# Two decoder layers: gated convolution, then paged differential attention, each with feed-forward

A Trainium2 kernel in Tile, and a series of changes to it. Each change is traced through the code, then its result is given.

Layer 0 mixes tokens with a gated convolution and layer 1 with attention over paged sample caches and prompt tokens; each is followed by a SiLU-gated feed-forward block. Many matrix products split fp32 operands into `hi` and `lo` parts and add three TensorE passes in PSUM. `InPhase` forms input projections from seven products of weight combinations and the activation combinations `xh` and `xl`. `OutPhase` works through groups of 128-row tiles, adds the residual in `ln_prompt`, normalizes, and queues transposes in `side`, which later loops pop between matmuls. Tile orders engines and slot reuse; the code's own order fixes when each queued step is emitted and which tile takes the next slot of a tag.

## The inputs

The reference program's inputs, by name, type and shape:

~~~text
x_prompt: float32 [1, 1024, 1024]
x_sample: float32 [8, 8, 1024]
state_conv: float32 [8, 2, 1024]
cache_k: float32 [160, 128, 16, 64]
cache_v: float32 [160, 128, 8, 128]
page_table: int32 [8, 16]
w_conv_in: float32 [1024, 3072]
w_conv: float32 [3, 1024]
w_conv_out: float32 [1024, 1024]
w_qkv: float32 [1024, 3072]
lambda_q1: float32 [64]
lambda_k1: float32 [64]
lambda_q2: float32 [64]
lambda_k2: float32 [64]
subln_g: float32 [128]
w_attn_out: float32 [1024, 1024]
ln_mix_g: float32 [2, 1024]
ln_mix_b: float32 [2, 1024]
w_ffn_in: float32 [2, 1024, 5632]
w_ffn_out: float32 [2, 2816, 1024]
ln_ffn_g: float32 [2, 1024]
ln_ffn_b: float32 [2, 1024]
~~~

## The kernel

This version passes the check below. Parts that the changes do not touch are left out, as marked.

~~~python
import math
from contextlib import ExitStack
from itertools import chain, cycle
import concourse.bass as bass
import concourse.tile as tile
from concourse import mybir
from concourse._compat import with_exitstack
F32 = mybir.dt.float32
F32R = mybir.dt.float32r
BF16 = mybir.dt.bfloat16
I32 = mybir.dt.int32
AF = mybir.ActivationFunctionType
ALU = mybir.AluOpType
AX = mybir.AxisListType
PSUM = bass.MemoryType.PSUM
P = 128
D = 1024
KT = D // P
NS = 64
NP = 1024
NT = NS + NP
CH = ((0, 32), (32, 32), (64, 240), (304, 272), (576, 240), (816, 272))
HALF = NT // 2
CW = HALF // 2
TT = (0,) + tuple(NS + P * i for i in range(NP // P))
F = 2816
FT = F // P
NSEQ = 8
DS = 8
NPAGE = 16
NH = 8
NPOOL = 160
SK = NPAGE * P
ALPHA = 4.0 ** 0.25
SCALE = 0.125
EPS = 1e-5
LAM_INIT = 0.8 - 0.6 * math.exp(-0.3)
PAIRED = ((0, 4, 1), (5, 2, 6), (3, 7))
PLAIN = ((0, 1, 2), (3, 4, 5), (6, 7))
B11, B21, B22, X1, X3, X2, X4 = range(7)
@with_exitstack
def decoder_kernel(ctx: ExitStack, tc: tile.TileContext, i_: dict, o_: dict):
    nc = tc.nc
    PE, ACT, DVE, POOL, SP = nc.tensor, nc.scalar, nc.vector, nc.gpsimd, nc.sync
    cst = ctx.enter_context(tc.tile_pool(name="cst", bufs=1))
    rawp = ctx.enter_context(tc.tile_pool(name="rawp", bufs=3))
    wsp = ctx.enter_context(tc.tile_pool(name="wsp", bufs=7))
    sml = ctx.enter_context(tc.tile_pool(name="sml", bufs=4))
    hp = ctx.enter_context(tc.tile_pool(name="hp", bufs=2, reuse_waits="tile"))
    drp = ctx.enter_context(tc.tile_pool(name="drp", bufs=1, space=bass.MemoryType.DRAM))
    ident = cst.tile([P, P], F32, name="ident")
    mhalf = cst.tile([P, 1], F32, name="mhalf")
    POOL.memset(mhalf, -0.5)
    gbT = cst.tile([P, 2, 2, KT], F32, name="gbT")
    q_dram = drp.tile([NP, D], F32, name="q_dram")
    z_dram = [drp.tile([P, NT], F32, name=f"z_dram{f}") for f in range(KT)]
    h_dram = [[drp.tile([P, NT], F32, name=f"h_dram{n}_{f}") for f in range(FT)] for n in range(2)]
    a_dram = [drp.tile([P, NT], F32, name=f"a_dram{f}") for f in range(KT)]
    x_dram = [[drp.tile([P, D], F32, name=f"x_dram{n}_{t}") for t in range(8)] for n in range(3)]
    s_dram = [drp.tile([P, 512], F32, name=f"s_dram{n}") for n in range(3)]
    def fv(ap):
        return ap.bitcast(F32)
    def split_to(hi, lo, src, eng=None):
        ACT.copy(hi, src)
        (eng or DVE).tensor_tensor(lo, src, fv(hi), op=ALU.subtract)
    def load_split(src, width=D, eng=None, sub=None, lo_raw=False):
        raw = rawp.tile([P, width], F32, name="raw", tag="raw")
        (eng or SP).dma_start(raw, src)
        hi = wsp.tile([P, width], F32R, name="whi", tag="w")
        lp, tag = (rawp, "raw") if lo_raw else (wsp, "w")
        lo = lp.tile([P, width], F32R, name="wlo", tag=tag)
        if sub is POOL:
            ACT.copy(hi, raw)
            for cs in (slice(0, width // 2), slice(width // 2, width)):
                POOL.tensor_tensor(lo[:, cs], raw[:, cs], fv(hi[:, cs]), op=ALU.subtract)
        else:
            split_to(hi, lo, raw, sub)
        return hi, lo, raw
    def passes(ah, al, bh, bl):
        return ((ah, bh), (ah, bl), (al, bh))
    def rstd_of(src, scale, bias):
        t = sml.tile([P, 1], F32, name="rs_t", tag="rs_t")
        n = src.shape[0]
        POOL.tensor_scalar(t[:n], src, scale, bias, op0=ALU.mult, op1=ALU.add)
        r = sml.tile([P, 1], F32, name="rs_r", tag="rs_r")
        POOL.tensor_tensor(r[:n], t[:n], mhalf[:n], op=ALU.pow)
        return r
    def fold(dst, src, eng=SP):
        for half in range(2):
            eng.dma_start(dst(half), src(half))
    class Combos:
        def __init__(self, pool):
            self.h = pool.tile([P, 7, 4, HALF], F32R, name="xh")
            self.l = pool.tile([P, 7, 4, HALF], F32R, name="xl")
        def put(self, n, cs, src, m=1):
            if m == 1:
                hi, lo = self.h[:, n, :, cs], self.l[:, n, :, cs]
            else:
                hi, lo = self.h[:, n:n + m, :, cs], self.l[:, n:n + m, :, cs]
            split_to(hi, lo, src)
        def pair(self, psum, x1, x2, q, gb):
            cs = slice(32 + q * P, 32 + q * P + P)
            def turned(k0):
                ps = psum.tile([P, 2, 512], F32, name="ptr", tag="b")
                out = []
                for n, x in enumerate((x1, x2)):
                    b = scp.tile([P, 4, P], F32, name="xb", tag="sc")
                    for k in range(4):
                        PE.transpose(ps[:, n, k * P:k * P + P], x[:, (k0 + k) * P:(k0 + k + 1) * P], ident)
                    for k in range(4):
                        ACT.activation(b[:, k, :], ps[:, n, k * P:k * P + P], AF.Identity,
                                       scale=gb[:, 0, k0 + k:k0 + k + 1], bias=gb[:, 1, k0 + k:k0 + k + 1])
                    out.append(b)
                return out
# ... lines 115 to 129 left out
        def sample(self, ps):
# ... lines 131 to 133 left out
            sc = scp.tile([P, 4, 4, 32], F32, name="scs", tag="sc")
# ... lines 135 to 147 left out
    class Weights:
        def __init__(self, src1, src2, eng=None, sub=None):
            self.src, self.eng, self.sub = (src1, src2), eng, sub
            self.done = {}
        def raw(self, n):
            if n not in self.done:
                t = rawp.tile([P, D], F32, name="raw", tag="raw")
                if self.eng:
                    for cs in (slice(0, 512), slice(512, D)):
                        self.eng.dma_start(t[:, cs], self.src[n][:, cs])
                else:
                    SP.dma_start(t, self.src[n])
                self.done[n] = t
            return self.done[n]
        def make(self, p):
            def half(n, k):
                return self.raw(n)[:, k * 512:k * 512 + 512]
            def scratch(name):
                return scp.tile([P, 512], F32, name=name, tag="sc")
# ... lines 167 to 182 left out
            w = wsp.tile([P, 2, 512], F32R, name="ws", tag="w")
            split_to(w[:, 0, :], w[:, 1, :], src, self.sub)
            if p == 6:
                DVE.tensor_tensor(self.s4, half(0, 1), self.s4, op=ALU.subtract)
            return w
    OPERAND = {1: B11, 2: B21, 3: B22, 4: X4, 5: X1, 6: X2, 7: X3}
    class InPhase:
        ROLE = {1: 1, 6: 1, 5: 1, 3: 1, 7: 7, 4: 7, 2: 2}
        def __init__(self, x, work):
# ... lines 192 to 194 left out
            self.order = [(0, p) for p in first]
            for n in range(len(work)):
                row = [(n, 7), (n, 6)] + ([(n + 1, 1)] if n + 1 < len(work) else []) + [(n, 5)]
                row += ([(n + 1, 2)] if n + 1 < len(work) else []) + [(n, 4), (n, 3)]
                self.steps += [(m, p, (1,) if m == 0 else (0, 1)) for m, p in row]
                self.order += [(m, p) for m, p in row if m]
            self.made, self.nxt, self.banks = {}, 0, {}
        def prep(self, live):
            while self.nxt < len(self.order) and len(self.made) < live:
                n, p = self.order[self.nxt]
                self.made[n, p] = self.work[n][0].make(p)
                self.nxt += 1
            return self.nxt == len(self.order)
        def products(self, ps, w, p, chunks):
            x, b = self.x, OPERAND[p]
            start = p in (1, 2, 7)
            for c in chunks:
                cs = slice(c * CW, c * CW + CW)
                for k in range(4):
                    ks = slice(k * P, k * P + P)
                    for m, (a, y) in enumerate(passes(w[:, 0, ks], w[:, 1, ks], x.h[:, b, k, cs], x.l[:, b, k, cs])):
                        PE.matmul(ps[:, c, :CW], a, y, start=(start and k == 0 and m == 0),
                                  stop=(k == 3 and m == 2), skip_group_check=True)
        def run(self, psum, after=None, tail=(), fill=()):
            tail, fill = list(tail), list(fill)
            assert len(tail) in (0, 2)
            live = 8
            self.prep(live)
            with tc.manual_schedule(engines={mybir.EngineType.PE}):
                for at, (n, p, chunks) in enumerate(self.steps):
                    put = self.work[n][1]
                    w = self.made[n, p]
                    if chunks != (0,):
                        del self.made[n, p]
                    role = self.ROLE[p]
                    if p == role and chunks != (1,):
                        self.banks[n, role] = psum.tile([P, 2, 512], F32, name=f"pin{p}", tag="b")
                    ps = self.banks[n, role]
                    self.products(ps, w, p, chunks)
                    c = slice(chunks[0], chunks[-1] + 1)
                    v = ps[:, c, :CW]
                    if p in (1, 6, 5):
                        ACT.copy(put.dst({1: 0, 6: 2, 5: 3}[p])[:, c], v)
                    if p in (2, 5, 4):
                        blk = {2: 0, 5: 3, 4: 2}[p]
                        d = put.dst(blk)[:, c]
                        DVE.tensor_tensor(d, d, self.banks[n, 7][:, c, :CW] if p == 5 else v, op=ALU.add)
                        if chunks != (0,):
                            put.done(blk)
                    elif p == 3 and chunks != (0,):
                        put.last(ps[:, :, :CW])
                    if chunks == (0,) and p in (5, 3) and tail:
                        tail.pop(0)()
                    if n == len(self.work) - 1 and p in (5, 4) and fill:
                        fill.pop(0)()
                    if self.prep(live) and after and len(self.made) <= 6:
                        after()
    class OutPhase:
        def __init__(self, nf, h_src, w_src, groups, sub=None):
            self.nf, self.h_src, self.w_src, self.groups, self.sub = nf, h_src, w_src, groups, sub
            self.steps = [(g, f) for g in range(len(groups)) for f in range(nf)]
            self.made, self.nxt, self.early = {}, 0, {}
        def prep(self, upto):
            while self.nxt < min(upto, len(self.steps)):
                g, f = self.steps[self.nxt]
                self.nxt += 1
                w = load_split(self.w_src[f], sub=self.sub)
                ts = self.groups[g]
                shape = [P, 3, P]
                raw = hp.tile(shape, F32, name="hr", tag="hr", bufs=1)
                n = 0
                while n < len(ts):
                    m = n + 1
                    while m < len(ts) and ts[m] == ts[m - 1] + 1 and ts[m] != 4:
                        m += 1
                    c0 = HALF * (ts[n] // 4) + 32 + ts[n] % 4 * P
                    SP.dma_start(raw[:, n:m, :],
                                 self.h_src[f][:, c0:c0 + (m - n) * P].rearrange("p (n t) -> p n t", t=P))
                    n = m
                hh = hp.tile(shape, F32R, name="hh", tag="hh")
                hl = hp.tile(shape, F32R, name="hl", tag="hl")
                split_to(hh[:, :len(ts)], hl[:, :len(ts)], raw[:, :len(ts)])
                hs = None
                if g == 0:
                    hs = hp.tile([P, 2, 32], F32, name="hs", tag="hs", bufs=1)
                    SP.dma_start(hs, self.h_src[f].rearrange("p (a t) -> p a t", a=2)[:, :, 0:32])
                    hs = hs.rearrange("p a t -> p (a t)")
                self.made[g, f] = w, hh, hl, hs
        def more(self, ahead=2):
            if self.nxt < ahead:
                self.prep(self.nxt + 1)
        def products(self, ps, g, f, n):
            (wh, wl, raw), hh, hl, hs = self.made[g, f]
            for hf in range(2):
                cs = slice(hf * 512, hf * 512 + 512)
                for m, (a, b) in enumerate(passes(hh[:, n, :], hl[:, n, :], wh[:, cs], wl[:, cs])):
                    PE.matmul(ps[:, hf, :], a, b, start=(f == 0 and m == 0), stop=(f == self.nf - 1 and m == 2))
        def fill(self, psum, n):
            def go():
                self.early[n] = psum.tile([P, 2, 512], F32, name="pout", tag="b")
                self.products(self.early[n], 0, 0, n)
            return go
        def run(self, psum, pool, res, res_s, ln, after=None):
            nf, groups = self.nf, self.groups
            gb = {}
            for n in () if nf == KT else (ln["n"] - 1, ln["n"]):
                gb[n] = [pool.tile([P, D], F32, name=f"ln{nm}{n}", tag=f"ln{nm}{n}", bufs=1) for nm in "gb"]
                for t, nm in zip(gb[n], ("ln_g", "ln_b")):
                    SP.dma_start(t, i_[nm][n:n + 1, :].partition_broadcast(P))
            side, kept = [], {}
            self.prep(2)
            for g, ts in enumerate(groups):
                last = g == len(groups) - 1
                pss = [self.early.get(n) if g == 0 and n in self.early else
                       psum.tile([P, 2, 512], F32, name="pout", tag="b") for n in range(len(ts))]
                if g == 0:
                    pq = psum.tile([P, 2, 512], F32, name="pouts", tag="b")
                    xs = (pool if gb else scp).tile([P, 512], F32, name="xs", tag="sc")
                    fold(lambda half: xs[half * NS:half * NS + NS, :], res_s)
                for t in ts:
                    kept[t] = pool.tile([P, D], F32, name="x", tag="x", bufs=4)
                    SP.dma_start(kept[t], res(t))
                    if gb:
                        POOL.tensor_tensor(kept[t], kept[t], gb[ln["n"] - 1][0], op=ALU.mult)
                        POOL.tensor_tensor(kept[t], kept[t], gb[ln["n"] - 1][1], op=ALU.add)
                late = 2 if last else 0
                wait = 3 if last else 1
                for f in range(nf - late):
                    for n, ps in enumerate(pss):
                        if not (g == f == 0 and n in self.early):
                            self.products(ps, g, f, n)
                    (wh, wl, raw), hh, hl, hs = self.made.pop((g, f))
                    if g == 0:
                        for half in range(2):
                            PE.matmul(pq[half * NS:half * NS + NS, 0, :], hs, raw[:, half * 512:half * 512 + 512],
                                      start=(f == 0), stop=(f == nf - 1), skip_group_check=True)
                    self.prep(g * nf + f + 3)
                    if last and after and f >= nf - 6:
                        after()
                    for _ in range(2 if last else 1):
                        if f >= wait and side:
                            side.pop(0)()
                if not last:
                    while side:
                        side.pop(0)()
                if g == 0:
                    ss = sml.tile([P, 1], F32, name="lsms", tag="lsms", bufs=2)
                    DVE.scalar_tensor_tensor(xs, xs, ALPHA, pq[:, 0, :], op0=ALU.mult, op1=ALU.add, accum_out=ss)
                    it = ln_sample(psum, xs, ss, ln)
                    next(it)
                    side += [lambda it=it: next(it, None)] * 5
                for n, t in enumerate(ts):
                    for f in range(nf - late, nf):
                        self.products(pss[n], g, f, n)
                    ln_prompt(kept[t], pss[n], t, gb.get(ln["n"]), ln)
                    if last and n == 0 and after:
                        after()
                for t in ts:
                    side += ln["turn"](t, kept)
            return side
    def ln_prompt(x, ps, t, gb, ln):
        s = sml.tile([P, 2], F32, name="lsm", tag="lsm")
        for hf in range(2):
            cs = slice(hf * 512, hf * 512 + 512)
            DVE.scalar_tensor_tensor(x[:, cs], x[:, cs], ALPHA, ps[:, hf, :], op0=ALU.mult, op1=ALU.add,
                                     accum_out=s[:, hf:hf + 1])
        nmu = sml.tile([P, 1], F32, name="nmu", tag="nmu")
        DVE.tensor_scalar(nmu, s[:, 0:1], s[:, 1:2], -1.0 / D, op0=ALU.add, op1=ALU.mult)
        ss = sml.tile([P, 1], F32, name="lss", tag="lss")
        ACT.activation(ps.rearrange("p a b -> p (a b)"), x, AF.Square, bias=nmu[:, 0:1], accum_out=ss)
        r = rstd_of(ss, 1.0 / D, EPS)
        if gb is None:
            DVE.tensor_scalar(x, x, nmu[:, 0:1], r[:, 0:1], op0=ALU.add, op1=ALU.mult)
            SP.dma_start(ln["keep"](t), x)
            return
        g, b = gb
        DVE.scalar_tensor_tensor(x, x, nmu[:, 0:1], g, op0=ALU.add, op1=ALU.mult)
        if ln["final"] and t == 7:
            for eng, cs in ((SP, slice(0, 512)), (ACT, slice(512, D))):
                DVE.scalar_tensor_tensor(x[:, cs], x[:, cs], r[:, 0:1], b[:, cs], op0=ALU.mult, op1=ALU.add)
# ... lines 375 to 378 left out
    def halves(dst, s):
        PE.matmul(dst, ident, s, start=True, stop=False, skip_group_check=True)
        PE.matmul(dst[0:NS], ident[:, NS:P], s, start=False, stop=True, skip_group_check=True)
        PE.matmul(dst[NS:P], ident[:, 0:NS], s, start=False, stop=True, skip_group_check=True)
    def ln_sample(psum, x, s, ln):
        gb = rawp.tile([P, 2, 512], F32, name="gbf", tag="raw")
# ... lines 385 to 390 left out
        ps = psum.tile([P, 2, 512], F32, name="pln", tag="b")
        halves(ps[:, 0, 0:1], s)
        nmu = sml.tile([P, 1], F32, name="nmus", tag="nmus", bufs=2)
        DVE.tensor_scalar(nmu, ps[:, 0, 0:1], -1.0 / D, None, op0=ALU.mult)
        ss = sml.tile([P, 1], F32, name="lsss", tag="lsss", bufs=2)
        ACT.activation(ps[:, 1, :], x, AF.Square, bias=nmu[:, 0:1], accum_out=ss)
        yield
        ps = psum.tile([P, 2, 512], F32, name="pln", tag="b")
        halves(ps[:, 0, 0:1], ss)
        t = sml.tile([P, 1], F32, name="lts", tag="lts", bufs=2)
# ... lines 401 to 408 left out
        if ln["turns"]:
            ps = psum.tile([P, 2, 512], F32, name="ptrs", tag="b")
# ... lines 411 to 413 left out
    def to_combos(psum, xc, n):
        def turn(t, kept):
            q = t % 4
            if q in kept and q + 4 in kept and t == max(q, q + 4):
                it = xc.pair(psum, kept[q], kept[q + 4], q, gbT[:, n])
                return [lambda: next(it), lambda: next(it)]
            return []
        return turn
    def to_plain(psum, xTh, xTl):
        def turn(t, kept):
            def go(pool=psum, tag="b"):
                x = kept[t]
                cs = slice(NS + t * P, NS + t * P + P)
                for j in range(2):
                    ps = pool.tile([P, 4, P], F32, name="ptr", tag=tag)
                    for k in range(4):
                        PE.transpose(ps[:, k, :], x[:, (4 * j + k) * P:(4 * j + k + 1) * P], ident)
                    js = slice(4 * j, 4 * j + 4)
                    split_to(xTh[:, js, cs], xTl[:, js, cs], ps)
            return [go]
        return turn
    def plain_sample(xTh, xTl, xsT):
        def turns(ps):
            hi, lo = (y[:, :, 0:NS].rearrange("p (h j) t -> p j h t", j=4) for y in (xTh, xTl))
            split_to(hi, lo, ps)
            DVE.tensor_copy(xsT.rearrange("p (h j) t -> p j h t", j=4), ps)
        return turns
    def norm(n, turn, turns, keep, keeps, final=False):
        return {"n": n, "turn": turn, "turns": turns, "keep": keep, "keeps": keeps, "final": final}
    def kept_in(n):
        return lambda t: x_dram[n][t], lambda half: s_dram[n][half * NS:half * NS + NS, :]
    class FeedForward:
        def __init__(self, layer, stage, xc):
            class Put:
                def __init__(self, f):
                    self.f, self.sg, self.hf = f, {}, {}
                def ev(self):
                    return stage.tile([P, 2, CW], F32, name="ev", tag="ev", bufs=5)
                def gate(self, t):
                    if t not in self.sg:
                        self.sg[t] = self.ev()
                    return self.sg[t]
                def dst(self, blk):
                    if blk == 0:
                        return self.gate(0)
                    if blk not in self.hf:
                        self.hf[blk] = self.ev()
                    return self.hf[blk]
                def store(self, t):
                    x = self.hf[t + 2]
                    DVE.tensor_tensor(x, x, self.sg[t], op=ALU.mult)
                    SP.dma_start(h_dram[layer][self.f][:, t * HALF:t * HALF + HALF], x.rearrange("p c n -> p (c n)"))
                def done(self, blk):
                    if blk == 0:
                        ACT.activation(self.sg[0], self.sg[0], AF.Silu)
                    elif blk == 2:
                        self.store(0)
                def last(self, ps):
                    ACT.activation(self.gate(1), ps, AF.Silu)
                    self.store(1)
# ... lines 474 to 476 left out
        def first(self):
            self.into.prep(min(len(self.into.made) + 1, 5))
        def run(self, psum, tail):
            self.into.run(psum, self.out.more, tail, [self.out.fill(psum, n) for n in range(2)])
    scs = ExitStack()
    scp = scs.enter_context(tc.tile_pool(name="scp", bufs=5, side="right", reuse_waits="tile"))
    with tc.tile_pool(name="psum0", bufs=4, space=PSUM) as psum:
        with ExitStack() as l0:
            xcp = l0.enter_context(tc.tile_pool(name="xc0", bufs=1, reuse_waits="tile"))
            xc = Combos(xcp)
            with tc.tile_pool(name="cvp", bufs=1, reuse_waits="tile") as cvp:
                taps = cvp.tile([P, KT, 3], F32, name="taps")
                stT = cvp.tile([P, KT, NSEQ, 2], F32, name="stT")
                cpT = cvp.tile([P, KT, 2], F32, name="cpT")
                csT = cvp.tile([P, KT, NSEQ, 2], F32, name="csT")
                def cv(name, n, odd):
                    return cvp.tile([P, 80 + 2 + NP], F32, name=name, tag=f"s{(2 * (name == 'u') + n + 2 * odd) % 4}")
                def ev(name):
                    return cvp.tile([P, 2, CW], F32, name=name, tag="ev", bufs=3)
                def load_x():
                    offs = {c0: KT * c0 for c0, _ in CH}
                    parts = (((0, 32), (64, 240)), ((32, 32), (576, 240))), (((304, 272),), ((816, 272),))
                    for ch in range(2):
                        cs = slice(ch * CW, ch * CW + CW)
                        for kk in range(2):
                            blk = {}
                            both = [cvp.tile([P, 4 * CW], F32, name="xb", tag=f"s{2 * kk + k}").rearrange(
# ... lines 504 to 512 left out
                            b11, b12, b21, b22 = blk[0, 0], blk[0, 1], blk[1, 0], blk[1, 1]
                            def put(n, x, sub=None):
                                ks = slice(2 * kk, 2 * kk + 2)
                                split_to(xc.h[:, n, ks, cs], xc.l[:, n, ks, cs], x, sub)
# ... lines 517 to 536 left out
                def flat(t):
                    return t.rearrange("p c n -> p (c n)")
                def sampled(ux):
                    return ux[:, 0:80].rearrange("p (q s) -> p q s", s=DS + 2)
                class Gate:
                    def __init__(self, f0):
                        self.f0, self.z = f0, {}
                    def dst(self, blk):
                        n, t = divmod(blk, 2)
                        if n not in self.z:
                            self.z[n] = cv("gc", n, self.f0 // 2 % 2)[:, 0:NT].rearrange(
                                "p (a c n) -> p a c n", a=2, c=2)
                        return self.z[n][:, t]
                    def done(self, blk):
                        pass
                    def last(self, ps):
                        ACT.copy(self.dst(1), ps)
                class Mix:
                    def __init__(self, f0, gate):
                        self.f0, self.gate, self.u, self.t = f0, gate, {}, {}
                    def dst(self, blk):
                        if blk not in self.t:
                            self.t[blk] = ev("ut")
                        return self.t[blk]
                    def done(self, blk):
                        n, t = divmod(blk, 2)
                        if n not in self.u:
                            ux = self.u[n] = cv("u", n, self.f0 // 2 % 2)
                            DVE.tensor_copy(sampled(ux)[:, :, 0:2], stT[:, self.f0 + n, :, :])
                            POOL.memset(ux[:, 80:82], 0.0)
                        ux = self.u[n]
                        tm, g = flat(self.t[blk]), flat(self.gate.z[n][:, t])
                        DVE.tensor_tensor(sampled(ux)[:, 4 * t:4 * t + 4, 2:], tm[:, 0:32].rearrange("p (q s) -> p q s", s=DS),
                                          g[:, 0:32].rearrange("p (q s) -> p q s", s=DS), op=ALU.mult)
                        DVE.tensor_tensor(ux[:, 82 + 512 * t:82 + 512 * t + 512], tm[:, 32:], g[:, 32:], op=ALU.mult)
                        if blk in (1, 2):
                            self.mix(n)
                    def last(self, ps):
                        ACT.copy(self.dst(1), ps)
                        self.done(1)
# ... lines 577 to 593 left out
                class Out:
                    def __init__(self, f0, gate):
                        self.f0, self.gate, self.t = f0, gate, {}
                    def dst(self, blk):
                        if blk == 2 and 2 not in self.t:
                            self.times(0, self.t[0])
                        if blk not in self.t:
                            self.t[blk] = ev("gbt")
                        return self.t[blk]
                    def times(self, blk, b):
                        z = self.gate.z[blk // 2][:, blk % 2]
                        DVE.tensor_tensor(z, b, z, op=ALU.mult)
                        if blk in (1, 2):
                            SP.dma_start(z_dram[self.f0 + blk // 2], self.gate.z[blk // 2].rearrange("p a c n -> p (a c n)"))
                    def done(self, blk):
                        if blk:
                            self.times(blk, self.t[blk])
                    def last(self, ps):
                        self.times(1, ps)
                for f0 in range(0, KT, 2):
# ... lines 614 to 623 left out
            stage = l0.enter_context(tc.tile_pool(name="fst0", bufs=2, reuse_waits="tile"))
            ff = FeedForward(0, stage, xc)
            with tc.tile_pool(name="co", bufs=2, side="right", reuse_waits="tile") as pool:
# ... lines 627 to 632 left out
        xsp = tc.tile_pool(name="xsp", bufs=1, reuse_waits="tile")
        xsT = xsp.__enter__().tile([P, KT, NS], F32, name="xsT")
        xtp = tc.tile_pool(name="xtp", bufs=1, side="right", reuse_waits="tile")
        xtp_pool = xtp.__enter__()
        xTh = xtp_pool.tile([P, KT, NT], F32R, name="xTh")
        xTl = xtp_pool.tile([P, KT, NT], F32R, name="xTl")
        with tc.tile_pool(name="fo0", bufs=2, reuse_waits="tile") as pool:
# ... lines 640 to 643 left out
    with tc.tile_pool(name="kvp", bufs=1, reuse_waits="tile") as kvp, \
         tc.tile_pool(name="ap", bufs=1, reuse_waits="tile") as ap, \
         tc.tile_pool(name="ap2", bufs=2, reuse_waits="tile") as ap2, \
         tc.tile_pool(name="psb", bufs=2, space=PSUM) as psb, \
         tc.tile_pool(name="pss", bufs=1, space=PSUM) as pss, \
         tc.tile_pool(name="pso", bufs=1, space=PSUM) as pso, \
         tc.tile_pool(name="ps2", bufs=2, space=PSUM) as ps2, \
         tc.manual_schedule(engines={mybir.EngineType.SP}):
        kv_slot = cycle(range(6))
        def kv_tile(name, shape, dtype=F32):
            return kvp.tile(shape, dtype, name=name, tag=f"kv{next(kv_slot)}")
        w0 = [load_split(i_["wqkv"][0, kh].rearrange("p k c -> p (k c)"), eng=POOL, lo_raw=kh == 0) for kh in range(2)]
        idb = ap2.tile([P, P], BF16, name="idb", bufs=1)
        cmask = ap2.tile([P, P], BF16, name="cmask", bufs=1)
        smask = ap.tile([P, 120], F32, name="smask")
        sel = ap.tile([P, 4], F32, name="sel")
        cmb = ap.tile([P, NS], F32, name="cmb")
        ropp = ap2.tile([P, 2, 8, 16], F32, name="ropp", bufs=1)
        rops = ap.tile([P, 2, 16], F32, name="rops")
        gs = ap2.tile([P, 1], F32, name="gs", bufs=1)
        lam6 = ap2.tile([P, 6, 64], F32, name="lam6", tag="pr", bufs=4)
        lamt = lam6[:, 0:4, :]
        ptab = ap.tile([1, NSEQ * NPAGE], I32, name="ptab")
        nlam = ap2.tile([P, 1], F32, name="nlam", bufs=1)
        lsum = ap.tile([P, 2], F32, name="lsum")
        lex = ap.tile([P, 2], F32, name="lex")
        lpr = lam6[:, 4:6, :]
        ccA = ap.tile([P, 2], F32, name="ccA")
# ... lines 672 to 684 left out
        def rope(dst, cos, sin):
            n = dst.shape[1]
            x12 = dst[..., 0:16]
            ta = ap2.tile([P, 8, 16], F32, name="ropa", tag="ropa", bufs=1)
            tb = ap2.tile([P, 8, 16], F32, name="ropb", tag="ropb", bufs=1)
            va, vb = ta[:, :n, :], tb[:, :n, :]
            DVE.tensor_tensor(va, x12, cos, op=ALU.mult)
            DVE.tensor_tensor(vb[..., 0:8], dst[..., 8:16], sin[..., 0:8], op=ALU.mult)
            DVE.tensor_tensor(vb[..., 8:16], dst[..., 0:8], sin[..., 8:16], op=ALU.mult)
            DVE.tensor_tensor(x12, va, vb, op=ALU.add)
        vs = ap.tile([P, 512], F32, name="vs")
        qT = ap.tile([P, 4, P], F32, name="qT")
        kTs = ap.tile([P, 4, P], F32, name="kTs")
        qpads = [ap.tile([P, NH, 32], F32, name=f"qpad{n}", tag=f"qpad{n}") for n in range(2)]
        for qp in qpads:
            POOL.memset(qp, 0.0)
        def turn_qk(ty, nat):
            ps = pss.tile([P, 4, P], F32, name="pst", tag="ps")
            for j in range(4):
                PE.transpose(ps[:, j, :], nat[:, j * P:(j + 1) * P], ident)
            ACT.activation((qT, kTs)[ty], ps, AF.Copy, scale=(SCALE, 1.0)[ty])
        def sample_projections():
            pend = None
            for ty in range(3):
                psq = pso.tile([P, 512], F32, name="psq", tag="po")
# ... lines 710 to 728 left out
                nat = vs if ty == 2 else ap2.tile([P, 512], F32, name="snat", tag="pr", bufs=4)
# ... lines 730 to 739 left out
        def sample_attention():
# ... lines 741 to 756 left out
            def prep(seq):
                qp = qpads[seq % 2]
                q5 = qT.rearrange("p j (f q s) -> p j f q s", f=2, q=NSEQ)
                for j in range(4):
                    for c in range(2):
                        cp = slice(c * 64, c * 64 + 64)
                        o0 = (j % 2) * 16 + c * 8
                        POOL.tensor_copy(qp[cp, j:j + 5:4, o0:o0 + 8], q5[cp, j, :, seq, :])
                S = ap.tile([P, SK + NS], F32, name="S", tag="S", bufs=1)
                mx = sml.tile([P, 5], F32, name="smx", tag="smx", bufs=2)
                return qp, S, mx
# ... lines 768 to 777 left out
            def fresh(st, seq):
                qp, S, mx = st
                ps = psb.tile([P, 512], F32, name="psN", tag="pb")
# ... lines 781 to 788 left out
            def softmax(st, seq):
                qp, S, mx = st
                nm = sml.tile([P, 1], F32, name="snm", tag="snm", bufs=2)
                DVE.tensor_reduce(nm, mx, axis=AX.X, op=ALU.max, negate=True)
                l5 = sml.tile([P, 5], F32, name="sl5", tag="sl5", bufs=2)
# ... lines 794 to 798 left out
                l = sml.tile([P, 1], F32, name="sl", tag="sl", bufs=2)
                DVE.tensor_reduce(l, l5, axis=AX.X, op=ALU.add)
                rl = sml.tile([P, 1], F32, name="srl", tag="srl", bufs=2)
                DVE.reciprocal(rl, l)
                cf = sml.tile([P, 2], F32, name="scf", tag="scf", bufs=2)
                DVE.tensor_scalar(cf, ccA, rl[:, 0:1], None, op0=ALU.mult)
                PT = ap.tile([P, NPAGE, P], F32, name="PT", tag="PT", bufs=1)
                PN = ap.tile([P, P], F32, name="PN", tag="PN", bufs=1)
                S2 = ap2.tile([P, 2, NS], F32, name="S2", tag="S2", bufs=1)
# ... lines 808 to 810 left out
            def turn(sv, g4):
                S, S2, PT, PN, cf = sv
                if g4 < 4:
                    ps = psb.tile([P, 4, P], F32, name="psT", tag="pb")
# ... lines 815 to 818 left out
                else:
                    ps = psb.tile([P, P], F32, name="psTN", tag="pb")
                    PE.transpose(ps, S2.rearrange("p a k -> p (a k)"), ident)
                    ACT.copy(PN, ps)
            def weigh(sv, seq, p, O):
                PT = sv[2]
                vp = page("v", seq, p)
                for t in range(4):
                    PE.matmul(O[32 * t:32 * t + 32, :], PT[:, p, 32 * t:32 * t + 32],
                              vp[:, 2 * t:2 * t + 2, :].rearrange("p h d -> p (h d)"),
                              start=(p == 0), stop=False, skip_group_check=True)
            def gather(sv, O):
# ... lines 831 to 836 left out
                os_ = ap2.tile([P, P], F32, name="osel", tag="osel", bufs=1)
# ... lines 838 to 840 left out
            def combine(os_):
                ps = psb.tile([NS, P], F32, name="psC", tag="pb")
                PE.matmul(ps, cmb, os_, start=True, stop=True)
                sq = ap2.tile([P, P], F32, name="sq", tag="sq", bufs=1)
                ss = sml.tile([P, 1], F32, name="sss", tag="sss", bufs=2)
                ACT.activation(sq[:NS], ps, AF.Square, accum_out=ss[:NS])
                on = ap2.tile([P, P], F32, name="son", tag="osel", bufs=1)
                ACT.copy(on[:NS], ps)
                return on, rstd_of(ss[:NS], 1.0 / P, EPS)
            def emit(onr, seq):
                on, r = onr
                POOL.tensor_scalar(on[:NS], on[:NS], r[:NS, 0:1], None, op0=ALU.mult)
                pt = psb.tile([P, NH, DS], F32, name="psOT", tag="pb")
                PE.transpose(pt.rearrange("p h s -> p (h s)"), on[:NS], ident[:NS, :NS])
                DVE.tensor_scalar(xsT[:, :, seq * DS:seq * DS + DS], pt, gs[:, 0:1], None, op0=ALU.mult)
            VLAG = 2
            st, sv, O, os_, on, ps = {}, {}, {}, {}, {}, None
            for g in range((NSEQ + 1) * NPAGE + VLAG + 6):
# ... lines 859 to 865 left out
                if 0 <= vseq < NSEQ:
                    if vp == 0:
                        O[vseq] = pso.tile([P, 256], F32, name="psO", tag="po")
# ... lines 869 to 871 left out
                if seq < NSEQ:
                    if p == 0:
                        st[seq] = prep(seq)
                    if p % 4 == 0:
                        ps = pss.tile([P, 4, P], F32, name="psS", tag="ps")
# ... lines 877 to 889 left out
        def step(x):
            credit[0] += x
            while credit[0] >= 1.0:
                credit[0] -= 1.0
                next(samp, None)
        RATE3 = 0.76
        with tc.manual_schedule(engines={mybir.EngineType.PE}):
            for pr in range(4):
                for ty, dst in enumerate((q_dram, o_["k_p"], o_["v_p"])):
# ... lines 899 to 904 left out
                    for tg in range(2):
                        nat = ap2.tile([P, 4, 256], F32, name="nat", tag="pr", bufs=4)
                        first = pr == ty == tg == 0
                        ps = [None] * 4
                        for kh, t in [(kh, t) for kh in range(2) for t in range(4)] if first else [(None, t) for t in range(4)]:
                            t0 = TT[1 + 4 * tg + t]
                            if t % 2 == 0 and not kh:
                                ps[t] = ps[t + 1] = ps2.tile([P, 2, 512], F32, name="psqkv", tag="s2")
# ... lines 913 to 937 left out
        ap3 = ap3s.enter_context(tc.tile_pool(name="ap3", bufs=2, side="right", reuse_waits="tile"))
        def head_load(h):
            cols = slice(h * P, h * P + P)
            out = []
            for src, nm in ((q_dram, "qn"), (o_["k_p"], "kn"), (o_["v_p"], "vn")):
                t = (rawp if nm != "vn" else ap3).tile([P, KT, P], F32, name=nm, tag="raw" if nm != "vn" else "vn")
                POOL.dma_start(t, src[:, cols].rearrange("(t p) c -> p t c", p=P))
                out.append(t)
            return out
        def head_turn(nat):
            out = []
            for t, sc in zip(nat[:2], (SCALE, 1.0)):
                th = wsp.tile([P, KT, P], F32R, name="qth", tag="w")
                tl = (wsp if sc == SCALE else ap3).tile([P, KT, P], F32R, name="qtl", tag="w")
                out.append((th, tl))
                for j in range(2):
                    ps = psb.tile([P, 4, P], F32, name="pstr", tag="pb")
# ... lines 955 to 960 left out
        def scores(q, k, i):
# ... lines 962 to 965 left out
            nms = sml.tile([P, 2], F32, name="pnm", tag="pnm")
            l = sml.tile([P, 2], F32, name="pl", tag="pl")
# ... lines 968 to 970 left out
            for c in range(2):
                if nb == 2 or c == 0:
                    ps = ps2.tile([P, 2, 512], F32, name="psS2", tag="s2")
                    pt = ap2.tile([P, NP], F32, name="pexp", tag="pr", bufs=4)
# ... lines 975 to 994 left out
            rl = sml.tile([P, 2], F32, name="prl", tag="prl")
            DVE.reciprocal(rl, ls)
            r1 = rl[:, 0:1]
            rr = sml.tile([P, 1], F32, name="prr", tag="prr")
# ... lines 999 to 1001 left out
        def mixed(h, i, r1, A, vn, ost):
            aT = ap3.tile([P, KT, P], F32, name="aT", tag="aT", bufs=1)
            for g4 in range(0, i + 1, 4):
                m = min(4, i + 1 - g4)
                ps = psb.tile([P, 4, P], F32, name="psaT", tag="pb")
                for k in range(m):
                    PE.transpose(ps[:, k, :], A[:, (g4 + k) * P:(g4 + k + 1) * P], ident)
                (ACT.copy if g4 == 0 else DVE.tensor_copy)(aT[:, g4:g4 + m, :], ps[:, :m, :])
            return h, i, r1, aT, vn, ost
        def values(h, i, r1, aT, vn, ost):
            po = psb.tile([P, P], F32, name="pso", tag="pb")
# ... lines 1013 to 1015 left out
            sq = ap2.tile([P, P], F32, name="sq", tag="sq", bufs=1)
# ... lines 1017 to 1019 left out
            if m == 3:
                on, sr = ost
                r = sml.tile([P, 4], F32, name="prs", tag="prs")
# ... lines 1023 to 1028 left out
        def place(h, i, on):
            ps = psb.tile([P, 4, P], F32, name="psoT", tag="pb")
            for k in range(4):
                PE.transpose(ps[:, k, :], on[:, k, :], ident)
            t0 = HALF * (i // 4) + 32
            oT = ap3.tile([P, 512], F32, name="oT", tag="oT", bufs=1)
            ACT.activation(oT, ps.rearrange("p a b -> p (a b)"), AF.Copy, scale=gs[:, 0:1])
            POOL.dma_start(a_dram[h][:, t0:t0 + 512], oT)
# ... lines 1037 to 1042 left out
        for h in range(NH):
# ... lines 1044 to 1047 left out
            for n in range(8):
                i = (n + 4) % 8
                if n % 4 == 0:
                    ost = (ap3.tile([P, 4, P], F32, name="ost", tag="ost", bufs=2),
                           ap3.tile([P, 8], F32, name="osr", tag="osr", bufs=3))
# ... lines 1053 to 1074 left out
    scp = scs.enter_context(tc.tile_pool(name="scq", bufs=5, side="right", reuse_waits="tile"))
    with tc.tile_pool(name="psum1", bufs=4, space=PSUM, reuse_waits="tile") as psum:
        with tc.tile_pool(name="xc1", bufs=1, reuse_waits="tile") as xcp, \
             tc.tile_pool(name="fst1", bufs=2, reuse_waits="tile") as stage:
            xc = Combos(xcp)
            ff = FeedForward(1, stage, xc)
            with tc.tile_pool(name="ao", bufs=2, side="right", reuse_waits="tile") as pool:
# ... lines 1082 to 1085 left out
        with tc.tile_pool(name="fo1", bufs=2, side="right", reuse_waits="tile") as pool:
            ff.out.run(psum, pool, *kept_in(2), norm(3, lambda t, kept: [], None, lambda t: o_["y_p"][t * P:t * P + P, :],
                                                     lambda half: o_["y_s"][:, half * 512:half * 512 + 512], True))
_OUTS = {
# ... lines 1090 to 1092 left out
def _layout(inp):
# ... lines 1094 to 1105 left out
    def in_tiles(w, groups):
        n = w.shape[1] // groups // P
        return c(w.reshape(KT, P, groups, n, P).transpose(3, 2, 1, 0, 4).reshape(n * groups, P, KT * P))
# ... lines 1109 to 1123 left out
    a["pairs"] = np.tile(np.eye(NS, dtype=f32), (2, 2))
# ... lines 1125 to 1136 left out
    def table(pos):
        ang = (pos.astype(f32)[:, None] * inv[None, :]).astype(f32)
        co, si = np.cos(ang).astype(f32), np.sin(ang).astype(f32)
        return np.concatenate([co, co], 1), np.concatenate([-si, si], 1)
# ... lines 1141 to 1145 left out
def kernel(**inputs):
# ... lines 1147 to 1151 left out
    ins = {k: nc.dram_tensor(k, v.shape, mybir.dt.from_np(v.dtype), kind="ExternalInput").ap()
           for k, v in arrays.items()}
    outs = {k: nc.dram_tensor(k, s, F32, kind="ExternalOutput").ap() for k, s in _OUTS.items()}
# ... lines 1155 to 1169 left out
~~~

## The check

Each version is built for the chip and then run in the instruction-level simulator with its race detector on. The run must end, and the outputs must be finite and agree with the reference within bounds. A version can fail by a data race (a PSUM bank conflict among them), a semaphore race, a deadlock, NaN or inf, wrong values, a read of memory that it has not written, or a refusal by the build. The simulator fills memory that was never written with NaN and refuses most reads of bytes that still belong to an earlier tile. Tile gives a tile its slot at its first write; tiles of one tag take their slots in the order in which the code first writes them, while other ready work may be reordered; a deadlock over slots is found when the kernel is built.

## Change 1, to the kernel above

~~~diff
--- before.py
+++ after.py
@@ -35,7 +35,7 @@
 SCALE = 0.125
 EPS = 1e-5
 LAM_INIT = 0.8 - 0.6 * math.exp(-0.3)
-PAIRED = ((0, 4, 1), (5, 2, 6), (3, 7))
+PAIRED = ((0, 1, 4), (2, 5, 6), (3, 7))
 PLAIN = ((0, 1, 2), (3, 4, 5), (6, 7))
 B11, B21, B22, X1, X3, X2, X4 = range(7)
 @with_exitstack
@@ -303,6 +303,7 @@
                     SP.dma_start(t, i_[nm][n:n + 1, :].partition_broadcast(P))
             side, kept = [], {}
             self.prep(2)
+            wait = 4 if nf == KT else 2
             for g, ts in enumerate(groups):
                 last = g == len(groups) - 1
                 pss = [self.early.get(n) if g == 0 and n in self.early else
@@ -318,7 +319,6 @@
                         POOL.tensor_tensor(kept[t], kept[t], gb[ln["n"] - 1][0], op=ALU.mult)
                         POOL.tensor_tensor(kept[t], kept[t], gb[ln["n"] - 1][1], op=ALU.add)
                 late = 2 if last else 0
-                wait = 3 if last else 1
                 for f in range(nf - late):
                     for n, ps in enumerate(pss):
                         if not (g == f == 0 and n in self.early):
~~~

The change reorders the row tiles in the first two groups of PAIRED and replaces the per-group `wait` in OutPhase.run with one value chosen from `nf`. Two things are to be checked: whether every tile in the four "x" slots is read by its `pair` steps before a later `kept` tile needs that slot, and whether `side` holds exactly zero or two entries wherever it reaches `InPhase.run` as `tail`.

With `nf` = 8 the "x" tiles are first written in the order 0, 1, 4, 2, 5, 6, 3, 7. The first four fill the slots, so 5 and 6 wait for two releases. Group 0 leaves five `ln_sample` entries and the two of pair (0, 4). Group 1 pops four at `f` = 4 to 7 and `while side:` pops three, all before `ln_prompt` reads tile 5. Pair (0, 4) needs no "x" tiles but its own, and takes the fourth slot of tag "b" beside three `pout` tiles, so it runs and frees 0 and 4. Tiles 3 and 7 take the slots of 1 and 5, whose pair runs in the last group's loop.

Group 1 leaves four entries, for (1, 5) and (2, 6). The last group runs `f` = 0 to 5 and pops two at 4 and two at 5, which empties `side`. Tile 7 then adds two, so `tail` has two and the assert holds. With `nf` = 22 at least 18 steps of a group have `f` >= 2, and no group of three tiles leaves more than eight entries.

The `prep` copies follow the new order: (0, 1) and (5, 6) are adjacent columns inside one half, and 4 starts its own copy.

Verdict: it passes the check.

Result: the version passed the check.

## Change 2, on top of change 1

~~~diff
--- before.py
+++ after.py
@@ -302,8 +302,8 @@
                 for t, nm in zip(gb[n], ("ln_g", "ln_b")):
                     SP.dma_start(t, i_[nm][n:n + 1, :].partition_broadcast(P))
             side, kept = [], {}
+            ln["junk"] = lambda: pool.tile([P, D], BF16, name="junk", tag="junk", bufs=1)
             self.prep(2)
-            wait = 4 if nf == KT else 2
             for g, ts in enumerate(groups):
                 last = g == len(groups) - 1
                 pss = [self.early.get(n) if g == 0 and n in self.early else
@@ -315,10 +315,8 @@
                 for t in ts:
                     kept[t] = pool.tile([P, D], F32, name="x", tag="x", bufs=4)
                     SP.dma_start(kept[t], res(t))
-                    if gb:
-                        POOL.tensor_tensor(kept[t], kept[t], gb[ln["n"] - 1][0], op=ALU.mult)
-                        POOL.tensor_tensor(kept[t], kept[t], gb[ln["n"] - 1][1], op=ALU.add)
                 late = 2 if last else 0
+                wait = 3 if last else 1
                 for f in range(nf - late):
                     for n, ps in enumerate(pss):
                         if not (g == f == 0 and n in self.early):
~~~

The change drops the two POOL operations that apply `gb[ln["n"] - 1]` to `kept[t]`, adds an `ln["junk"]` tile factory, and sets `wait` per group again. Two things are to be checked: whether `kept[t]` already carries the previous norm's gain and bias when `ln_prompt` reads it as the residual, and whether the per-group `wait` leaves `side` at a length that `InPhase.run` accepts.

For `nf` = `KT`, `gb` stays empty, so `ln_prompt` takes its `gb is None` branch: `x` becomes `(x + nmu) * r` and goes to `ln["keep"](t)` with no gain or bias. In that phase the prompt rows get gain and bias only in `pair`, through `gbT`, on the way to `xh` and `xl`. Layer 1's feed-forward output phase then loads its residual from `kept_in(2)` for norm 3, the bare normalized rows. In the version it starts from, the two POOL operations turned them into `x * g + b`. Now the tiles of `gb[ln["n"] - 1]` are still loaded, but `ln_prompt` scales the bare rows by `ALPHA` and adds the product to them. The feed-forward input had the gain and bias; its residual does not.

With `nf` = 8, group 1 pops seven entries at `f` = 1 to 7, exactly five plus two. The last group's four entries fit the six pops at `f` = 3 to 5, and tile 7 adds two, so `tail` is accepted. The `junk` lambda makes no tile by being stored.

The build and run therefore end normally, and the prompt rows of `y_p` are wrong.

Verdict: it gives wrong values.

Result: the version gave wrong values.

~~~text
output 0 (1, 1024, 1024): relative error 1.387e-01 (under 2e-2 is asked for); farthest at (0, 915, 391): 1.5629334449768066 for 0.824201762676239
output 1 (8, 8, 1024): relative error 3.300e-06 (under 2e-2 is asked for); farthest at (7, 1, 123): 1.6225380897521973 for 1.6225521564483643
output 2 (1, 2, 1024): relative error 8.168e-07 (under 2e-2 is asked for); farthest at (0, 0, 133): -3.2410993576049805 for -3.2411041259765625
output 3 (1, 1024, 16, 64): relative error 2.662e-02 (under 2e-2 is asked for); farthest at (0, 455, 10, 23): -0.3252507448196411 for -0.19876758754253387
output 4 (1, 1024, 8, 128): relative error 2.719e-02 (under 2e-2 is asked for); farthest at (0, 509, 0, 114): -0.863174557685852 for -0.9921269416809082
[cut]
~~~

## Change 3, on top of change 1

~~~diff
--- before.py
+++ after.py
@@ -217,7 +217,6 @@
                                   stop=(k == 3 and m == 2), skip_group_check=True)
         def run(self, psum, after=None, tail=(), fill=()):
             tail, fill = list(tail), list(fill)
-            assert len(tail) in (0, 2)
             live = 8
             self.prep(live)
             with tc.manual_schedule(engines={mybir.EngineType.PE}):
@@ -243,7 +242,7 @@
                             put.done(blk)
                     elif p == 3 and chunks != (0,):
                         put.last(ps[:, :, :CW])
-                    if chunks == (0,) and p in (5, 3) and tail:
+                    if chunks == (0,) and p in (5, 4, 3) and tail:
                         tail.pop(0)()
                     if n == len(self.work) - 1 and p in (5, 4) and fill:
                         fill.pop(0)()
@@ -331,9 +330,8 @@
                     self.prep(g * nf + f + 3)
                     if last and after and f >= nf - 6:
                         after()
-                    for _ in range(2 if last else 1):
-                        if f >= wait and side:
-                            side.pop(0)()
+                    if f >= wait and side:
+                        side.pop(0)()
                 if not last:
                     while side:
                         side.pop(0)()
~~~

The change pops one `side` entry per `f` in every group, removes the assert on `tail`, and also pops `tail` at first-chunk steps with `p` equal to 4. Two things are to be checked: whether every `tail` entry runs before second-chunk products read the `xh` and `xl` columns it writes, and whether tag "b" has a free slot for `ptr` beside the live `pin` banks at each pop.

The last group starts with four `side` entries, two each for pairs (1, 5) and (2, 6). `wait` is 4 and the loop ends at `f` = 5, so single pops run only the entries of (1, 5). Tile 7 adds two, and `tail` arrives with four; no assert stops it. The chunk-0 steps with `p` 5, 4 and 3 pop three. The second `next(it)` of pair (3, 7) is never called.

That pair fills columns 32 + 3 * 128 = 416 to 543, and chunk 1 reads 272 to 543. In layer 0 `load_x` wrote those columns earlier, so the products silently use stale data. Layer 1 builds a new `Combos` in `xc1` on bytes that closed pools used. There the part left to the second resumption stays unwritten, and the first of the `passes` reads `x.h`. The simulator refuses that `xh` read before any output is compared.

Tag "b" is not at fault: during chunk 0, roles 1, 7 and 2 hold three `pin` tiles and one `ptr` takes the fourth slot.

Verdict: it reads memory that it has not written, or goes out of bounds.

Result: the version read memory that it had not written, or went out of bounds.

~~~text
RuntimeError: Attempt to read data for sbuf tensor xh_23101 (id: 2538) accessed memory that's potentially conflicting with
  - vpg_22711 (line 652, id: 2466)
~~~

## Change 4, on top of change 1

~~~diff
--- before.py
+++ after.py
@@ -217,7 +217,6 @@
                                   stop=(k == 3 and m == 2), skip_group_check=True)
         def run(self, psum, after=None, tail=(), fill=()):
             tail, fill = list(tail), list(fill)
-            assert len(tail) in (0, 2)
             live = 8
             self.prep(live)
             with tc.manual_schedule(engines={mybir.EngineType.PE}):
@@ -331,9 +330,8 @@
                     self.prep(g * nf + f + 3)
                     if last and after and f >= nf - 6:
                         after()
-                    for _ in range(2 if last else 1):
-                        if f >= wait and side:
-                            side.pop(0)()
+                    if f >= wait and side:
+                        side.pop(0)()
                 if not last:
                     while side:
                         side.pop(0)()
~~~

The change pops one `side` entry per `f` in every group of OutPhase.run, including the last, and removes the assert on the length of `tail` in InPhase.run. Two things are to be checked: whether the first-chunk steps with `p` in (5, 3) are enough to call every `tail` entry, and whether all `xh` and `xl` columns that a chunk's products read are written by `pair` beforehand.

Group 1 leaves four entries in `side`: two for pair (1, 5), then two for (2, 6). In the last group `late` is 2, so `f` runs 0 to 5, and with `wait` = 4 only two single pops happen. They finish (1, 5). Tile 7 appends two more, so `tail` has four entries. In `InPhase.run` the chunk-0 steps with `p` 5 and 3 pop one each, which runs pair (2, 6). Both entries of pair (3, 7) remain in the local list and are dropped when `run` returns.

`pair` sets `cs` to 32 + `q` * 128 onward, so `q` = 3 owns columns 416 to 543. `products` for chunk 1 reads columns 272 to 543. In layer 0 columns 416 to 543 still hold the values from `load_x`; the result is wrong but every byte was written. Layer 1's `Combos(xcp)` is fresh, laid over memory that earlier, closed pools held, and nothing fills its columns 416 to 543. The first chunk-1 product whose matmul takes `x.h` reads them, and the simulator stops on `xh` there, ahead of any comparison of outputs.

Verdict: it reads memory that it has not written, or goes out of bounds.

Result: the version read memory that it had not written, or went out of bounds.

~~~text
RuntimeError: Attempt to read data for sbuf tensor xh_23079 (id: 2536) accessed memory that's potentially conflicting with
  - xsT_9016 (line 632, id: 798)
  - vpg_22621 (line 652, id: 2453)
~~~
